# A change to a kernel

A Trainium2 kernel in raw Bass. Each change is traced through the code before it is run; then its result is given, and at the end why.

## The inputs

From the reference program:

~~~python
D_MODEL = 1024
BATCH = 1
SEQ = 256
DEPTH = 1
N_BRANCH = 4
BRANCH_WIDTH = 512
RWKV_HEADS = 8
RWKV_HEAD_DIM = BRANCH_WIDTH // RWKV_HEADS
RWKV_DECAY_RANK = 64
RWKV_ICL_RANK = 64
RWKV_VALUE_RANK = 32
RWKV_GATE_RANK = 128
RWKV_LNX_EPS = 64e-5
HGRN_HEADS = 4
HGRN_HEAD_DIM = BRANCH_WIDTH // HGRN_HEADS
MLSTM_HEADS = 4
MLSTM_HEAD_DIM = BRANCH_WIDTH // MLSTM_HEADS
CHUNK = 64
LRU_BLOCKS = 8
LRU_BLOCK_DIM = BRANCH_WIDTH // LRU_BLOCKS
LRU_C = 8.0
CONV_WIDTH = 4
N_EXPERTS = 32
TOP_K = 4
D_EXPERT = 1024
SWIGLU_LIMIT = 7.0
SWIGLU_ALPHA = 1.702
EXPERT_BLOCK = 128
D_PLE = 256
LN_EPS = 1e-5
NORM_EPS = 1e-6
DEEPNORM_ALPHA = (2 * DEPTH) ** 0.25
DEEPNORM_BETA = (8 * DEPTH) ** -0.25
RWKV_SPLITS = (BRANCH_WIDTH, BRANCH_WIDTH, BRANCH_WIDTH, RWKV_DECAY_RANK, RWKV_ICL_RANK, RWKV_GATE_RANK)
RWKV_COLS = 3 * BRANCH_WIDTH + RWKV_DECAY_RANK + RWKV_ICL_RANK + RWKV_GATE_RANK
HGRN_COLS = 4 * BRANCH_WIDTH
MLSTM_COLS = 4 * BRANCH_WIDTH + 2 * MLSTM_HEADS
def setup_inputs(seed=0):
    out = dict(first_inputs(seed))
    for name, value in second_inputs(seed + 1).items():
        if name != "x":
            out[name + "_2"] = value
    return out
def setup_inputs(seed=0):
    import zlib
    import numpy as np
    out = dict(_drawn_inputs(seed))
    spreads = {}
    factors = {'rwkv_w2': 2.7,
     'rwkv_lnx_b': 3.67,
     'mlstm_conv_b': 3.399,
     'mlstm_i_bias': 200.0,
     'lru_bx': 7.214,
     'lru_ba': 8.0,
     'expert_b_gu': 4.614,
     'expert_b_down': 3.439,
     'ev_a_q_norm_2': 8.0,
     'ev_a_k_norm_2': 8.0,
     'od_c_q_norm_2': 8.0,
     'od_c_k_norm_2': 8.0,
     'od_c_sinks_2': 8.0,
     'od_d_scale_2': 3.005}
    for name, (base, spread) in spreads.items():
        noise = np.random.default_rng([zlib.crc32(name.encode()), seed]).standard_normal(out[name].shape)
        drawn = base * np.exp(spread * noise) if base else spread * noise
        out[name] = jnp.asarray(drawn.astype(out[name].dtype))
    for name, factor in factors.items():
        out[name] = (out[name] * factor).astype(out[name].dtype)
    return out
~~~

## The kernel

This version passes the check below. Parts that the changes do not touch are left out, as marked.

~~~python
from contextlib import ExitStack
import numpy as np
import concourse.bass as bass
from concourse import mybir
F32 = mybir.dt.float32
ALU = mybir.AluOpType
ACT = mybir.ActivationFunctionType
AX = mybir.AxisListType
P = 128
T1 = 256
META = 16
T2 = T1 + META
# ... lines 13 to 22 left out
RC = 16
# ... lines 24 to 94 left out
def constants():
    i = np.arange(P)
    c = {}
    c["eye"] = np.eye(P)
# ... lines 99 to 113 left out
    t = np.arange(T1)
    every = np.ones((P, 1))
    c["restart_rwkv"] = every * (t % RC != 0)
    c["restart_row"] = every * (t != 0)
    pair, tm, col_pair, col_tm = i // RC % 4, i % RC, i[:64] // RC, i[:64] % RC
# ... lines 119 to 124 left out
    levels = [np.eye(P)]
# ... lines 126 to 147 left out
    return {k: np.ascontiguousarray(v, dtype=np.float32) for k, v in c.items()}
CONST_SETS = {"all": ["eye", "ones", "ones_pair"],
# ... lines 150 to 154 left out
              "ret": ["rot", "cos", "sin", "ret_q", "ret_k"], "ret_heads": ["ret_mask", "head_gather", "head_spread"],
              "odd": ["swa_mask", "pool_inv", "pair_gather", "pair_spread"]}
class Signal:
    def __init__(self, sem, count=0):
        self.sem, self.posts, self.takes, self.turn, self.turn_post = sem, count, count, None, None
# ... lines 160 to 162 left out
    def post(self):
        self.posts += 1
        return self.sem, 1
    def take(self, n=1):
        self.takes += n
        return self.sem, self._value(self.takes, self.turn)
    def posted(self):
        return self.sem, self._value(self.posts, self.turn_post)
# ... lines 171 to 173 left out
    def begin(self, i, per, posts=False):
        if posts:
            self.turn_post, self._p0 = (i, per), self.posts
        else:
            self.turn, self._t0 = (i, per), self.takes
    def end(self, times, posts=False):
        if posts:
            per, self.turn_post = self.turn_post[1], None
            assert self.posts - self._p0 == per, (self.sem, "posts", self.posts - self._p0, per)
            self.posts = self._p0 + per * times
# ... lines 184 to 187 left out
def counters(signals):
    return [(q.posts, q.takes) for q in signals]
def set_counters(signals, saved):
    for q, (posts, takes) in zip(signals, saved):
        q.posts, q.takes = posts, takes
class Weights:
    def __init__(self, ring, loaded, used):
        self.ring, self.loaded, self.used, self.at, self.pending, self.turn = ring, loaded, used, 0, None, None
    def take(self, pe, n=1):
        chunk, place = divmod(self.at, CHUNK_TILES)
        slot = chunk % SLOTS
        assert place + n <= CHUNK_TILES
        if place == 0:
            uses = chunk // SLOTS + 1
            if self.turn is not None:
                uses = self.turn[0] * self.turn[1] + uses
            pe.wait_ge(self.loaded[slot], uses * 16)
            assert self.pending is None
            if chunk:
                self.pending = (chunk - 1) % SLOTS
        self.at += n
        return self.ring[:, slot, place * P:(place + n) * P]
# ... lines 210 to 215 left out
def recycle(K):
    K.spare += [(s.sem, s.posts) for s in K.counts if s.takes in (s.start, s.posts)]
    K.counts = []
def matmul(K, out, lhsT, rhs, start, stop, signal=None):
    ins = K.nc.tensor.matmul(out, lhsT, rhs, start=start, stop=stop)
    if signal is not None:
        ins.then_inc(*signal.post())
    elif K.weights.pending is not None:
        ins.then_inc(K.weights.used[K.weights.pending], 1)
        K.weights.pending = None
    return ins
def stream_linear(K, pe, n_out, x, k_tiles, tokens, ready, free, banks=(0, 1, 2, 3), side=None, x_ready=None):
# ... lines 228 to 247 left out
def linker(eng, chain):
    def then(ins):
        ins.then_inc(*chain.post())
        eng.wait_ge(*chain.posted())
    return then
class Norm:
    def __init__(self, K, st, name, x, out, lhsT, count, eps, mean=True, whole=False, banks=(4, 5)):
        self.K, self.x, self.out, self.lhsT, self.count, self.eps, self.mean, self.whole = \
# ... lines 256 to 290 left out
    def dve(self, dve, chain, last):
        K, c = self.K, 1.0 / self.count
        if self.mean:
            dve.drain().then_inc(*self.given.post())
            if self.whole:
                dve.wait_ge(*self.summed.take())
                dve.tensor_scalar(self.rstd[:, :], K.bank[self.banks[0]][:, 0:self.t], c, None, ALU.mult).then_inc(*chain.post())
                dve.wait_ge(*chain.posted())
                mean = self.rstd[:, :].rearrange("p (a t) -> p a t", a=1).to_broadcast([P, self.n, self.t])
                dve.tensor_tensor(out=self.out, in0=self.x, in1=mean, op=ALU.subtract).then_inc(*chain.post())
            else:
                parts = self._parts()
                dve.wait_ge(*self.summed.take(len(parts)))
                for b, i, m in parts:
                    dve.scalar_tensor_tensor(out=flat(self.out[:, i:i + m, :]), in0=K.bank[b][:, 0:m * self.t], scalar=-c,
                                             in1=flat(self.x[:, i:i + m, :]), op0=ALU.mult, op1=ALU.add).then_inc(*chain.post())
            dve.wait_ge(*chain.posted())
# ... lines 308 to 313 left out
        for b, i, m in parts:
# ... lines 315 to 317 left out
            ins.then_inc(*(self.var if (b, i, m) == parts[-1] else chain).post())
        dve.wait_ge(*self.root.take())
        dve.reciprocal(self.rstd[:, :], self.rstd[:, :]).then_inc(*chain.post())
        dve.wait_ge(*chain.posted())
# ... lines 322 to 325 left out
class HeadNorm:
    def __init__(self, K, st, name, n, squares, gather, spread, count, sum_bank, banks):
        self.K, self.n, self.squares, self.gather_by, self.spread_by, self.count, self.sum_bank, self.banks = \
            K, n, squares, gather, spread, count, sum_bank, banks
        self.rows = st.enter_context(K.nc.sbuf_tensor(name + "_head_rms", [HEAD_ROWS, T2], F32))
        self.squared, self.gathered, self.var, self.root, self.inverse, self.ready, self.free, self.chain = \
# ... lines 332 to 359 left out
def end_stage(K):
# ... lines 361 to 369 left out
        act.drain().then_inc(K.stage_done, 1)
        act.wait_ge(K.stage_done, 3 * n)
    @K.block.vector
    def _(dve):
        dve.drain().then_inc(K.stage_done, 1)
        dve.wait_ge(K.stage_done, 3 * n)
# ... lines 376 to 386 stand in the diff
    def _(pool):
        for dst, src in pairs:
            pool.dma_start(dst, src).then_inc(K.small_loaded, 16)
    K.small_loads += len(pairs)
def log_sigmoid(K, st, name, x, out):
    a = st.enter_context(K.nc.sbuf_tensor(name + "_abs", list(x.shape), F32))
# ... lines 393 to 396 left out
    def act_log(act, chain):
        act.wait_ge(*abs_ready.take())
        act.activation(a[:, :], a[:, :], ACT.Exp, scale=-1.0).then_inc(*chain.post())
        act.wait_ge(*chain.posted())
# ... lines 401 to 406 left out
def rwkv_branch(K):
    nc, block, bank, col = K.nc, K.block, K.bank, K.col
    T = T1
    y = K.y_branch[:, 0]
    with ExitStack() as st:
        def sb(name, shape):
            return st.enter_context(nc.sbuf_tensor("rwkv_" + name, shape, F32))
        con = load_constants(K, st, "rwkv")
        w2a2, g2 = sb("w2a2", [P, W]), sb("g2", [P, W])
        load(K, [(w2a2[:, :], K.dram["rwkv_w2a2"]), (g2[:, :], K.dram["rwkv_g2"])])
        loads = 16 * K.small_loads
# ... lines 418 to 425 stand in the diff
        with ExitStack() as middle:
            tw, sg, av, lw, kk, nrm, en = (middle.enter_context(nc.sbuf_tensor("rwkv_" + n, shape, F32)) for n, shape in (
                ("tanh_w", [64, T]), ("sig_g", [P, T]), ("a", [P, 4, T]), ("log_w", [P, 4, T]), ("kk", [P, 4, T]),
                ("kk_norm", [P, 4, T]), ("exp_neg", [P, 4, T])))
        bonus = sq
# ... lines 431 to 487 left out
        def _(dve):
# ... lines 489 to 507 left out
                ins = dve.tensor_tensor_scan(out=lsum[:, q, :], data0=con["restart_rwkv"][:, :], data1=lw[:, q, :],
                                             initial=0.0, op0=ALU.mult, op1=ALU.add)
                then(ins)
            dve.tensor_tensor(out=lprev[:, :, :], in0=lsum[:, :, :], in1=lw[:, :, :], op=ALU.subtract).then_inc(*sums_ready.post())
            for q in range(4):
                then(dve.tensor_scalar(kk[:, q, :], k[:, q, :], col("rwkv_k_k", q), None, ALU.mult))
# ... lines 514 to 520 stand in the diff
            then(dve.reciprocal(nrm[:, :, :], nrm[:, :, :]))
            then(dve.tensor_tensor(out=nrm[:, :, :], in0=kk[:, :, :], in1=nrm[:, :, :], op=ALU.mult))
            dve.wait_ge(*exps_ready.take())
            then(dve.scalar_tensor_tensor(out=at[:, :, :], in0=nrm[:, :, :], scalar=-1.0, in1=lprev[:, :, :], op0=ALU.mult, op1=ALU.mult))
            then(dve.tensor_tensor(out=bt[:, :, :], in0=nrm[:, :, :], in1=av[:, :, :], op=ALU.mult))
            then(dve.tensor_tensor(out=bt[:, :, :], in0=bt[:, :, :], in1=en[:, :, :], op=ALU.mult))
            then(dve.tensor_tensor(out=rt[:, :, :], in0=r, in1=ew[:, :, :], op=ALU.mult))
            then(dve.tensor_tensor(out=kk[:, :, :], in0=r, in1=kt[:, :, :], op=ALU.mult))
# ... lines 529 to 534 left out
            then(dve.tensor_tensor(out=kt[:, :, :], in0=kt[:, :, :], in1=en[:, :, :], op=ALU.mult))
# ... lines 536 to 538 left out
        rwkv_chunks(K, st, con, ops, ew, y)
# ... lines 540 to 557 left out
def rwkv_chunks(K, st, con, ops, ew, y):
    nc, block, bank = K.nc, K.block, K.bank
    NCH, R = T1 // RC, 64
    def sb(name, shape):
        return st.enter_context(nc.sbuf_tensor("rwkv_" + name, shape, F32))
    cur = sb("chunk", [P, 5, R])
    xar = sb("ar_by_pair", [P, 2, 4 * (R + RC)])
    state = sb("state", [P, 4, 64])
    mt_b, mt_k, m_b = sb("mt_b", [P, 2, R]), sb("mt_k", [P, 2, R]), sb("m_b", [P, R])
# ... lines 567 to 569 left out
    x1, x2, x4, x8 = (sb(n, [P, R]) for n in ("x1", "x2", "x4", "x8"))
    rhs, u, y_rows = sb("rhs", [P, 64]), sb("u", [P, 64]), sb("y_rows", [P, 64])
    to_pe, to_dve, rows_ready, rows_sb, y_sb, y_turned, y_done, chain = (
        new_signal(K, "rwc_" + n) for n in ("for_tensor", "for_vector", "rows_ready", "rows_sb", "y_rows", "y_turned", "y_done", "chain"))
    rows_too = rows_sb.reader()
    halves = (slice(0, 64), slice(64, P))
    eye = K.con["eye"]
    def product(out, lhsT, rhs, start=True, stop=True):
# ... lines 578 to 610 stand in the diff
            product(lambda h: bank[1][h, 0:R], lambda h: m2[h, :], lambda h: x1[h, :])
            product(lambda h: bank[2][h, 0:R], lambda h: m2t[h, :], lambda h: m2[h, :])
            product(lambda h: bank[3][h, 0:R], lambda h: m2[h, :], lambda h: m2t[h, :]).then_inc(*to_dve.post())
            v = lambda h: rows_vbk[h, 0, :]
            product(lambda h: bank[6][h, 0:64], lambda h: mt_k[h, 0, :], v, False, True).then_inc(*to_dve.post())
            product(lambda h: bank[7][h, 0:64], lambda h: mt_k[h, 1, :], v, False, False)
            growth = lambda h: bank[5][h, 0:256]
            by = lambda x: lambda h: x[h, :, :].rearrange("p a v -> p (a v)")
            pe.wait_ge(*to_pe.take())
            gate()
            product(lambda h: bank[0][h, 0:R], lambda h: m4t[h, :], lambda h: m4[h, :])
            product(lambda h: bank[1][h, 0:R], lambda h: m4[h, :], lambda h: x2[h, :]).then_inc(*to_dve.post())
            product(growth, lambda h: rows_vbk[h, 2, :], by(v_by), True, False)
# ... lines 624 to 638 stand in the diff
    @block.scalar
    def _(act):
        with act.Fori(0, NCH) as i:
            rows_ready.begin(i, 1)
            y_turned.begin(i, 2)
            y_done.begin(i, 1, posts=True)
            act.wait_ge(*rows_ready.take())
            act.activation(rows_vbk[:, :, :].rearrange("p a v -> p (a v)"), bank[3][:, 0:192], ACT.Copy).then_inc(*rows_sb.post())
            act.wait_ge(*y_turned.take())
            act.activation(y_rows[:, :], bank[7][:, 0:64], ACT.Copy).then_inc(*y_sb.post())
            act.wait_ge(*y_turned.take())
            act.activation(y[:, :, bass.ds(i * RC, RC)], bank[4][:, 0:64].rearrange("p (a t) -> p a t", a=4), ACT.Copy)\
               .then_inc(*y_done.post())
            rows_ready.end(NCH)
            y_turned.end(NCH)
            y_done.end(NCH, posts=True)
    @block.vector
    def _(dve):
        then = linker(dve, chain)
        then(dve.memset(xar[:, :, :], 0.0))
        then(dve.memset(state[:, :, :], 0.0))
# ... lines 660 to 676 stand in the diff
            dve.wait_ge(*rows_too.take())
            dve.tensor_tensor(out=v_by[:, :, :], in0=by_pair(rows_vbk[:, 0, :]), in1=pair, op=ALU.mult)
            dve.tensor_tensor(out=x1[:, :], in0=mt_b[:, 0, :], in1=con["rwkv_one"][:, :], op=ALU.add)
            dve.wait_ge(*to_dve.take())
            dve.tensor_copy(m2[:, :], bank[0][:, 0:R])
            dve.tensor_copy(m2t[:, :], bank[1][:, 0:R]).then_inc(*to_pe.post())
            dve.wait_ge(*to_dve.take())
            dve.tensor_tensor(out=x2[:, :], in0=x1[:, :], in1=bank[1][:, 0:R], op=ALU.add)
            dve.tensor_copy(m4[:, :], bank[2][:, 0:R])
            dve.tensor_copy(m4t[:, :], bank[3][:, 0:R]).then_inc(*to_pe.post())
            dve.wait_ge(*to_dve.take())
            dve.tensor_copy(rhs[:, :], bank[6][:, 0:64])
# ... lines 689 to 703 stand in the diff
        dve.wait_ge(*y_done.posted())
def hgrn_branch(K):
    nc, block, bank, col = K.nc, K.block, K.bank, K.col
    T = T1
    y = K.y_branch[:, 1]
    with ExitStack() as st:
        def sb(name, shape):
            return st.enter_context(nc.sbuf_tensor("hgrn_" + name, shape, F32))
        con = load_constants(K, st, "hgrn")
# ... lines 713 to 721 left out
        v_ready, v_free, inputs = new_signal(K, "hg_v_ready"), new_signal(K, "hg_v_free"), new_signal(K, "hg_inputs")
# ... lines 723 to 729 left out
        def _(pe):
            stream_linear(K, pe, 12, lambda kt: K.x[:, kt, 0:T], DT, T, z_ready, z_free)
            stream_tokens(K, pe, lambda kt: K.x[:, kt, :], [(0, P), (P, P)], 4, v_ready, v_free, (4, 5))
            for level in range(9):
                pe.wait_ge(*level_ready.take())
                if level < 8:
                    for h in range(4):
                        for b in range(2):
                            at = h * T + b * P
                            ins = nc.tensor.matmul(bank[(2 * h + b) // 4 + 2 * (level % 2)][:, (2 * h + b) % 4 * P:(2 * h + b) % 4 * P + P],
                                                   kl[:, at:at + P], ql[:, at:at + P], start=True, stop=True)
# ... lines 741 to 746 left out
            for h in range(4):
                o = bank[4 + h // 2][:, h % 2 * T:(h % 2 + 1) * T]
                cols = slice(h * P, (h + 1) * P)
# ... lines 750 to 755 left out
        def _(act):
# ... lines 757 to 764 left out
            act.activation(flat(k[:, :, :]), flat(f[:, :, :]), ACT.Sigmoid, scale=-1.0).then_inc(*inputs.post())
# ... lines 766 to 787 left out
        def _(dve):
# ... lines 789 to 792 left out
            dve.wait_ge(*inputs.take())
# ... lines 794 to 835 left out
def mlstm_branch(K):
    nc, block, bank, col = K.nc, K.block, K.bank, K.col
    T = T1
    y = K.y_branch[:, 2]
    with ExitStack() as st:
        def sb(name, shape):
            return st.enter_context(nc.sbuf_tensor("mlstm_" + name, shape, F32))
        con = load_constants(K, st, "mlstm")
        wg, gb = sb("w_gates", [P, DT, 8]), sb("gate_bias", [4, 2])
        load(K, [(wg[:, :, :], K.dram["mlstm_w_gates"]), (gb[:, :], K.dram["mlstm_gate_bias"])])
# ... lines 846 to 867 left out
        def _(pe):
            def side(n):
                if n == 3:
                    pe.wait_ge(K.small_loaded, loads)
                    for f in range(2):
                        for kt in range(DT):
                            ins = nc.tensor.matmul(bank[6 + f][0:4, 0:T], wg[:, kt, 4 * f:4 * f + 4], K.x[:, kt, 0:T],
                                                   start=kt == 0, stop=kt == DT - 1)
                        ins.then_inc(*gate_ready.post())
            stream_linear(K, pe, 12, lambda kt: K.x[:, kt, 0:T], DT, T, z_ready, z_free, side=side)
            pe.wait_ge(*rows_ready.take())
            for b in range(2):
                nc.tensor.transpose(bank[2][:, 4 * b:4 * b + 4], gs[:, b * P:(b + 1) * P], K.con["eye"][0:4, 0:4])
# ... lines 881 to 884 left out
            stream_tokens(K, pe, lambda kt: K.x[:, kt, :], [(0, P), (P, P)], 4, v_ready, v_free, (0, 1))
# ... lines 886 to 978 left out
def lru_branch(K):
    nc, block, bank, col = K.nc, K.block, K.bank, K.col
    T = T1
    y = K.y_branch[:, 3]
    with ExitStack() as st:
        def sb(name, shape):
            return st.enter_context(nc.sbuf_tensor("lru_" + name, shape, F32))
        wx = sb("wx_wa", [P, 8, P])
        load(K, [(wx[:, :, :], K.dram["lru_w"])])
# ... lines 988 to 1000 left out
        def _(pe):
            def gate(j):
                if j >= 4:
                    pe.wait_ge(*g_free.take())
                nc.tensor.matmul(bank[4 + j % 4][:, 0:T], wx[:, j, :], xc[:, j % 4, :], start=True, stop=True).then_inc(*g_ready.post())
            def side(n):
# ... lines 1007 to 1009 left out
                if n >= 12:
                    gate(n - 12)
            stream_linear(K, pe, 8, lambda kt: K.x[:, kt, 0:T], DT, T, z_ready, z_free, side=side)
            for j in range(4, 8):
                gate(j)
# ... lines 1015 to 1060 left out
def merge(K):
    nc, block, bank, col = K.nc, K.block, K.bank, K.col
    T = T1
    with ExitStack() as st:
        def sb(name, shape):
            return st.enter_context(nc.sbuf_tensor("merge_" + name, shape, F32))
        gate, prod = sb("gate", [P, 2, T]), sb("product", [P, 2, T])
# ... lines 1068 to 1092 left out
        def _(act):
            for i in range(4 * DT):
# ... lines 1095 to 1097 left out
                act.activation(gate[:, i % 2, :], bank[i % 2][:, 0:T], ACT.Sigmoid).then_inc(*g_sb.post())
# ... lines 1099 to 1101 left out
        def _(dve):
            then = linker(dve, link)
            for i in range(4 * DT):
# ... lines 1105 to 1108 left out
                dve.tensor_tensor(out=dst, in0=bank[2 + i % 2][:, 0:T], in1=gate[:, i % 2, :], op=ALU.mult).then_inc(*b_free.post())
# ... lines 1110 to 1127 left out
def router_and_ple(K):
    nc, block, bank = K.nc, K.block, K.bank
    T = T1
    with ExitStack() as st:
        def sb(name, shape):
            return st.enter_context(nc.sbuf_tensor("router_" + name, shape, F32))
        rw, rb = sb("w", [P, DT, NE]), sb("bias", [P, NE])
        p_in, bd = sb("p", [P, 2, T]), sb("b_down", [NE, D])
        load(K, [(rw[:, :, :], K.dram["router_w"]), (rb[:, :], K.dram["router_b"]), (p_in[:, :, :], K.dram["p"]),
# ... lines 1137 to 1143 left out
        con = load_constants(K, st, "router")
# ... lines 1145 to 1161 left out
                        ins = nc.tensor.transpose(bank[4 + half][:, k * P:(k + 1) * P], K.x[:, 4 * half + k, b * P:(b + 1) * P], K.con["eye"][:, :])
# ... lines 1163 to 1165 left out
            nc.tensor.matmul(bank[6][:, 0:NE], con["before"][:, :], K.chosen[:, 0, 0:NE], start=True, stop=True)
            nc.tensor.matmul(bank[6][:, NE:2 * NE], K.con["ones"][:, :], K.chosen[:, 0, 0:NE], start=True, stop=False)
            nc.tensor.matmul(bank[6][:, NE:2 * NE], con["before"][:, :], K.chosen[:, 1, 0:NE], start=False, stop=True)
# ... lines 1169 to 1173 left out
                ins = nc.tensor.transpose(bank[4][0:NE, b * P:(b + 1) * P], K.gates_rows[:, b, 0:NE], K.con["eye"][:, :])
# ... lines 1175 to 1232 left out
def experts(K):
    nc, block, bank = K.nc, K.block, K.bank
    T, S, HW = T1, SLOTS_SMALL, D // 2
    with ExitStack() as st:
        def sb(name, shape):
            return st.enter_context(nc.sbuf_tensor("expert_" + name, shape, F32))
        con = load_constants(K, st, "experts")
        bgu = sb("b_gu", [NE, 2 * D])
        load(K, [(bgu[:, :], K.dram["expert_b_gu"])])
# ... lines 1242 to 1246 left out
        gate, sg, h = sb("gate_part", [P, 4, HW]), sb("sigmoid", [P, 4, HW]), sb("hidden", [P, 4, HW])
# ... lines 1248 to 1252 left out
        assert K.weights.at % (CHUNK_TILES * SLOTS) == 0
        LINKS = 6
        rows = (slice(0, S), slice(S, 2 * S))
        def both(eng, i, signals, body):
            tokens = eng.value_load(K.load_of[0:1, bass.ds(i, 1)], min_val=0, max_val=T)
            saved, at, pending = counters(signals), K.weights.at, K.weights.pending
# ... lines 1259 to 1262 left out
            if eng is nc.tensor:
                K.weights.at, K.weights.pending = at, pending
# ... lines 1265 to 1288 left out
        def _(pe):
            eye = K.con["eye"][:, :]
# ... lines 1291 to 1296 left out
            def turn_next(pe):
                pe.wait_ge(*xs_sb.take())
                for j in range(4):
                    ins = nc.tensor.transpose(bank[4][:, j * P:(j + 1) * P], xs[:, j * P:(j + 1) * P], eye)
                ins.then_inc(*xt_ready.post())
            def few(pe):
# ... lines 1303 to 1307 left out
                for b in range(2):
                    nc.tensor.transpose(bank[2][:, b * P:(b + 1) * P], spread[:, b, :, :].rearrange("p a s -> p (a s)"), eye)
                gather_next(pe)
                pe.wait_ge(*h_ready.take())
                for j in range(4):
                    ins = nc.tensor.transpose(bank[5][:, j * P:(j + 1) * P], h[:, 0, j * P:(j + 1) * P], eye)
# ... lines 1314 to 1322 left out
            def many(pe):
# ... lines 1324 to 1331 left out
                for b in range(2):
                    for k in range(DT):
                        ins = nc.tensor.transpose(bank[2 * b + k // 4][:, k % 4 * P:(k % 4 + 1) * P], h[:, 2 * b + k // 4, k % 4 * P:(k % 4 + 1) * P], eye)
# ... lines 1335 to 1344 left out
            with pe.Fori(0, NE) as i:
                for q, n in taken:
                    q.begin(i, n)
# ... lines 1348 to 1352 left out
            K.weights.at += EXPERT_TILES * (NE - 1)
        @block.scalar
        def _(act):
# ... lines 1356 to 1358 left out
            def few(act):
                act.wait_ge(*gate_sb.take())
                act.activation(sg[:, 0, :], gate[:, 0, :], ACT.Sigmoid, scale=1.702).then_inc(*sig_ready.post())
# ... lines 1362 to 1366 left out
            def many(act):
                act.wait_ge(*gate_sb.take())
                act.activation(flat(sg[:, :, :]), flat(gate[:, :, :]), ACT.Sigmoid, scale=1.702).then_inc(*sig_ready.post())
# ... lines 1370 to 1380 left out
            with act.Fori(0, NE) as i:
                for q, n in taken:
                    q.begin(i, n)
# ... lines 1384 to 1387 left out
        def _(dve):
# ... lines 1389 to 1391 left out
            def even_out(dve, before):
                while link.posts < before + LINKS:
                    dve.memset(pad[:, link.posts - before:link.posts - before + 1], 0.0).then_inc(*link.post())
# ... lines 1395 to 1398 left out
            def select_next(dve, e):
                dve.tensor_copy(sel[:, :], K.con["eye"][0:NE, e].to_broadcast([NE, P])).then_inc(*sel_ready.post())
            def few(dve, e, after):
                before = link.posts
# ... lines 1403 to 1408 left out
                dve.tensor_scalar(gate[:, 0, :], bank[0][:, :], 7.0, None, ALU.min).then_inc(*gate_sb.post())
                dve.wait_ge(*sig_ready.take())
                then(dve.tensor_tensor(out=gate[:, 0, :], in0=gate[:, 0, :], in1=sg[:, 0, :], op=ALU.mult))
                dve.wait_ge(*up_ready.take())
                then(dve.tensor_scalar(h[:, 0, :], bank[1][:, :], 7.0, -7.0, ALU.min, ALU.max))
                dve.scalar_tensor_tensor(out=h[:, 0, :], in0=h[:, 0, :], scalar=1.0, in1=gate[:, 0, :], op0=ALU.add, op1=ALU.mult)\
# ... lines 1415 to 1425 left out
            def many(dve, e, after):
                before = link.posts
# ... lines 1428 to 1430 left out
                for n in range(4):
                    ins = dve.tensor_scalar(gate[:, n, :], bank[n][:, :], 7.0, None, ALU.min)
                ins.then_inc(*gate_sb.post())
                dve.wait_ge(*sig_ready.take())
                then(dve.tensor_tensor(out=flat(gate[:, :, :]), in0=flat(gate[:, :, :]), in1=flat(sg[:, :, :]), op=ALU.mult))
# ... lines 1436 to 1439 left out
                dve.scalar_tensor_tensor(out=flat(h[:, :, :]), in0=flat(h[:, :, :]), scalar=1.0, in1=flat(gate[:, :, :]), op0=ALU.add, op1=ALU.mult)\
# ... lines 1441 to 1452 left out
            pick_next(dve, slice(0, 1))
            select_next(dve, slice(0, 1))
            dve.wait_ge(*gathered.take())
            dve.tensor_copy(xs[:, :], bank[3][:, :]).then_inc(*xs_sb.post())
            with dve.Fori(0, NE) as i:
                e, after = bass.ds(i, 1), bass.ds(i + 1, 1)
                for q, n in taken:
                    q.begin(i, n)
                link.begin(i, LINKS, posts=True)
# ... lines 1462 to 1465 left out
                link.end(NE, posts=True)
    end_stage(K)
def second_norm(K):
    nc, block, bank, col = K.nc, K.block, K.bank, K.col
    with ExitStack() as st:
        ln = Norm(K, st, "l2", K.acc[:, :, :], K.acc[:, :, :], K.con["ones"][:, :], D, 1e-5, whole=True)
        link, normed = new_signal(K, "l2_dve_chain"), new_signal(K, "l2_normed")
        load(K, [(K.x[:, :, 0:META], K.dram["meta"])])
# ... lines 1474 to 1476 left out
        def _(pe):
            for j in range(DT):
                for b in range(2):
                    ins = nc.tensor.transpose(bank[j // 2][:, j % 2 * T1 + b * P:j % 2 * T1 + (b + 1) * P], K.moe[:, b, j * P:(j + 1) * P],
                                              K.con["eye"][:, :])
# ... lines 1482 to 1509 left out
        self.K = K
# ... lines 1511 to 1540 left out
def swiglu(K, gain, layer, last=False):
    nc, block, bank = K.nc, K.block, K.bank
    T = T2
    name = f"{gain[:4]}_{layer}"
    with ExitStack() as st:
        def sb(n, shape):
            return st.enter_context(nc.sbuf_tensor(name + n, shape, F32))
# ... lines 1548 to 1591 left out
class Attention:
    def __init__(self, K, st, name, q, k, v, mask, out, sink=None):
        self.K, self.q, self.k, self.v, self.mask, self.out, self.sink = K, q, k, v, mask, out, sink
        sb = lambda n, s: st.enter_context(K.nc.sbuf_tensor(name + n, s, F32))
# ... lines 1596 to 1598 left out
        self.s_ready, self.max_ready, self.e_ready, self.p_ready, self.t_ready, self.pt_ready, self.o_ready, self.o_free, self.chain, self.ac = \
# ... lines 1600 to 1603 left out
    def tensor(self, pe):
        K, nc, bank = self.K, self.K.nc, self.K.bank
# ... lines 1606 to 1609 left out
        def values(n):
# ... lines 1611 to 1615 left out
            for kt, (k0, kn) in enumerate(Q3):
                ins = nc.tensor.matmul(bank[4 + n % 2][r:r + 64, 0:qn], self.v(h, kt)[0:kn, :], self.pt[0:kn, n % 2, kt, 0:qn],
                                       start=kt == 0, stop=kt == 2)
# ... lines 1619 to 1621 left out
        for n, (h, qt, q0, qn) in enumerate(all_turns):
            pe.wait_ge(*self.p_ready.take())
            for kt, (k0, kn) in enumerate(Q3):
                ins = nc.tensor.transpose(bank[2 + n % 2][0:kn, kt * P:kt * P + qn], self.p[0:qn, n % 2, k0:k0 + kn], K.con["eye"][0:qn, 0:qn])
# ... lines 1626 to 1632 left out
    def scalar(self, act):
        K, bank = self.K, self.K.bank
        all_turns = self.turns()
        def turned(n):
# ... lines 1637 to 1641 left out
            else:
                for kt in range(2):
                    act.activation(self.pt[:, b, kt, 0:qn], bank[2 + b][:, kt * P:kt * P + qn], ACT.Copy)
# ... lines 1645 to 1655 left out
    def vector(self, dve):
        K, bank = self.K, self.K.bank
        then = linker(dve, self.chain)
# ... lines 1659 to 1690 left out
def even_mixer(K):
    nc, block, bank, col = K.nc, K.block, K.bank, K.col
    T = T2
    with ExitStack() as outer:
        def sb(st, name, shape):
            return st.enter_context(nc.sbuf_tensor("even_" + name, shape, F32))
        y = sb(outer, "y", [P, 12, T])
# ... lines 1698 to 1706 stand in the diff
            heads = HeadNorm(K, st, "ev", 8, y[:, 4:12], con["pair_gather"], con["pair_spread"], 64, 6, (4, 5))
            wiw = sb(early, "w_iw", [P, DT, 8])
            load(K, [(wiw[:, :, :], K.dram["ev_w_iw"]), (gains[:, :], K.dram["ev_gains"])])
            loads = 16 * K.small_loads
            hn, iq = sb(early, "hn", [P, DT, T]), sb(early, "iq_ik", [P, 5, T])
# ... lines 1712 to 1717 left out
            attn = Attention(K, st, "dsa", lambda h: aqk[64 * (h % 2):64 * (h % 2) + 64, h // 2, :],
                             lambda h: aqk[64 * (h % 2):64 * (h % 2) + 64, 4 + h // 2, :],
                             lambda h, kt: av[:, kt, 64 * h:64 * h + 64], lambda qt: score[:, qt, :], y)
            @block.tensor
            def _(pe):
                def index_scores(n):
# ... lines 1724 to 1726 left out
                    rr = slice(64 * (h % 2), 64 * (h % 2) + 64)
# ... lines 1728 to 1806 left out
        retention(K, ret_con, bq, bg, bv, y)
        out_projection(K, "ev", y, 12)
def retention(K, con, bqk, bg, bv, y):
    nc, block, bank = K.nc, K.block, K.bank
    T = T2
    with ExitStack() as st:
        def sb(name, shape):
            return st.enter_context(nc.sbuf_tensor("ret_" + name, shape, F32))
        rotation_loads = 16 * K.small_loads
        con = dict(con, **load_constants(K, st, "ret_heads"))
# ... lines 1817 to 1819 left out
        r_ready, r_free, rotated, s_ready, s_sb, o_ready, o_free, link, normed = \
            (new_signal(K, "re_" + n) for n in ("turned", "turned_read", "rotated", "scores_ready", "scores_sb", "out_ready", "out_free", "chain", "normed"))
# ... lines 1822 to 1825 left out
        def _(pe):
# ... lines 1827 to 1834 left out
            def scores(h):
                rr = slice(64 * (h % 2), 64 * (h % 2) + 64)
# ... lines 1837 to 1892 left out
    block, bank = K.block, K.bank
# ... lines 1894 to 1910 left out
def odd_mixer(K):
    nc, block, bank, col = K.nc, K.block, K.bank, K.col
    T = T2
    with ExitStack() as st:
        def sb(name, shape):
            return st.enter_context(nc.sbuf_tensor("odd_" + name, shape, F32))
        con = load_constants(K, st, "odd")
        gains, sinks, dmix = sb("gains", [P, 2]), sb("sinks", [P, 8]), sb("d_mix", [P, 4, P])
        load(K, [(gains[:, :], K.dram["od_gains"]), (sinks[:, :], K.dram["od_sinks"]), (dmix[:, :, :], K.dram["od_mix"])])
# ... lines 1920 to 1927 left out
        z_ready, z_free, v_ready, v_free, link = (new_signal(K, "od_" + n) for n in ("z_ready", "z_free", "v_ready", "v_free", "chain"))
# ... lines 1929 to 1931 left out
        attn = Attention(K, st, "swa", lambda h: cqk[64 * (h % 2):64 * (h % 2) + 64, h // 2, :],
                         lambda h: cqk[64 * (h % 2):64 * (h % 2) + 64, 4 + h // 4, :],
                         lambda h, kt: cv[:, kt, 64 * (h // 4):64 * (h // 4) + 64],
# ... lines 1935 to 2000 left out
SMALL = {"rwkv_w2a2": (P, W), "rwkv_g2": (P, W), "mlstm_w_gates": (P, DT, 8), "mlstm_gate_bias": (4, 2), "lru_w": (P, 8, P),
         "router_w": (P, DT, NE), "router_b": (P, NE), "p": (P, 2, T1), "expert_b_down": (NE, D), "expert_b_gu": (NE, 2 * D), "meta": (P, DT, META),
         "ev_w_iw": (P, DT, 8), "ev_gains": (P, 2), "od_gains": (P, 2), "od_sinks": (P, 8), "od_mix": (P, 4, P)}
def build(nc, upto=len(STAGES)):
    K = Kernel()
    K.nc = nc
# ... lines 2007 to 2009 left out
    x_in = dram("x_t", (P, DT, T1))
    cols_in = dram("columns", (P, N_COLS))
    K.dram = {n: dram("in_" + n, s) for n, s in SMALL.items()}
    K.const_dram = {n: dram("const_" + n, v.shape) for n, v in constants().items()}
    out = dram("out_t", (P, DT, T1), "ExternalOutput")
    with ExitStack() as ctx:
        def sb(name, shape):
            return ctx.enter_context(nc.sbuf_tensor(name, shape, F32))
        sem = lambda name: ctx.enter_context(nc.semaphore(name))
        K.new_semaphore, K.spare, K.counts = sem, [], []
        K.bank = [ctx.enter_context(nc.psum_tensor(f"bank{i}", [P, 512], F32)) for i in range(8)]
        ring = sb("weight_ring", [P, SLOTS, CHUNK_TILES * P])
        K.x = sb("x", [P, DT, T2])
        K.cols = sb("columns_sb", [P, N_COLS])
        K.col = lambda name, j: K.cols[:, COL_AT[name] + j:COL_AT[name] + j + 1]
        loaded = [sem(f"weights_loaded{i}") for i in range(SLOTS)]
        used = [sem(f"weights_used{i}") for i in range(SLOTS)]
        K.weights = Weights(ring, loaded, used)
        K.small_loaded, K.small_loads = sem("small_loaded"), 0
        K.x_loaded, K.cols_loaded, K.stage_done, stored = sem("x_loaded"), sem("cols_loaded"), sem("stage_done"), sem("stored")
        K.stages = 0
        K.rms = RmsOfX(K, ctx)
        K.block = ctx.enter_context(nc.Block())
        @K.block.sync
        def _(sp):
            sp.dma_start(K.x[:, :, 0:T1], x_in).then_inc(K.x_loaded, 16)
# ... lines 2036 to 2038 left out
            with sp.Fori(1, K_ROUNDS[0]) as i:
                for slot in range(SLOTS):
                    sp.wait_ge(used[slot], i)
                    sp.dma_start(ring[:, slot, :], stream[bass.ds(i * SLOTS + slot, 1), :, :].rearrange("a p n -> (a p) n"))\
                        .then_inc(loaded[slot], 16)
        K.con = {c: sb("c_" + c, [P, K.const_dram[c].shape[1]]) for c in CONST_SETS["all"]}
        load(K, [(K.con[c][:, :], K.const_dram[c]) for c in CONST_SETS["all"]])
        with ExitStack() as first:
            K.y_branch = first.enter_context(nc.sbuf_tensor("y_branches", [P, 4, WT, T1], F32))
            for s in STAGES[:min(upto, 5)]:
                s(K)
        with ExitStack() as moe:
            K.gates = moe.enter_context(nc.sbuf_tensor("gates", [NE, T1], F32))
# ... lines 2052 to 2055 left out
            K.acc = moe.enter_context(nc.sbuf_tensor("moe_sum", [P, DT, T1], F32))
# ... lines 2057 to 2067 left out
def layout(inputs):
    a = {k: np.asarray(v) for k, v in inputs.items()}
    kt = lambda w: w.reshape(-1, P, w.shape[-1]).transpose(1, 0, 2)
# ... lines 2071 to 2075 left out
    at = 0
    for name, idx, ks, cols, order in tile_groups():
        w = src[name] if name in src else a[name] if idx is None else a[name][idx]
        for c0 in range(0, 1):
# ... lines 2080 to 2084 left out
            for q, (k, c) in enumerate(seq):
                t = at + q
                stream[t // CHUNK_TILES, :, t % CHUNK_TILES, :] = w[k * P:(k + 1) * P, c:c + P]
            at += n
    arrays = {"weight_stream": stream.reshape(N_CHUNKS, P, CHUNK_TILES * P)}
    arrays["x_t"] = a["x"][0].T.reshape(DT, P, T1).transpose(1, 0, 2)
    arrays["columns"] = np.concatenate([a[n].reshape(-1, P).T for n, _ in COLUMNS], 1)
    small = {
        "rwkv_w2a2": np.concatenate([a["rwkv_w2"][0], a["rwkv_a2"][0]], 0), "rwkv_g2": a["rwkv_g2"][0],
        "mlstm_w_gates": kt(a["w_in_first"][:, 1792 + 2048 + 2048:1792 + 2048 + 2056]),
        "mlstm_gate_bias": np.stack([a["mlstm_i_bias"][0], a["mlstm_f_bias"][0]], 1),
        "router_w": kt(a["router_w"][0]), "router_b": np.broadcast_to(a["router_b"][0], (P, NE)),
        "p": a["p"][0, 0].T.reshape(2, P, T1).transpose(1, 0, 2), "expert_b_down": a["expert_b_down"][0],
        "expert_b_gu": a["expert_b_gu"][0],
        "meta": a["meta_tokens_2"].T.reshape(DT, P, META).transpose(1, 0, 2),
        "ev_w_iw": kt(ev[:, 2112:2120]),
# ... lines 2101 to 2110 left out
    arrays.update({"in_" + n: v for n, v in small.items()})
    arrays.update({"const_" + n: v for n, v in constants().items()})
    return {k: np.ascontiguousarray(v) for k, v in arrays.items()}
def kernel(**inputs):
# ... lines 2115 to 2117 left out
    arrays = layout(inputs)
# ... lines 2119 to 2121 left out
    return np.ascontiguousarray(y.transpose(1, 0, 2).reshape(D, T1).T.reshape(1, T1, D))
~~~

## The check

Each version is built for the chip and then run in the instruction-level simulator with its race detector on. The run must end, and the outputs must be finite and agree with the reference within bounds. A version can fail by a data race, a semaphore race, a deadlock, NaN or inf, wrong values, a read of memory that it has not written, or a refusal by the build. The simulator fills memory that was never written with NaN and refuses most reads of bytes that still belong to an earlier tile. The race detector takes semaphore waits and drains, with what follows from them, as order. Queue order serves between TensorE's matmuls and transposes, except in the row-tile case below; on another engine it does not order a compute instruction's write after an earlier compute instruction's read, whatever the distance. It also counts as data races, when nothing orders them, two engines on one PSUM bank and 32-partition quadrant, reads included; two matmuls from different row tiles of one tiling mode into one bank and quadrant; and two Pool instructions in which different Q7 cores both read or both write the same 16 partitions, the cores being counted from each operand's start partition. A wait on an engine's compute instruction covers its earlier compute instructions. Most reads of SBUF or PSUM bytes last written under another tensor's name are refused, padding included.

## Change 1, to the kernel above

~~~diff
--- before.py
+++ after.py
@@ -376,11 +376,16 @@
     @K.block.gpsimd
     def _(pool):
         pool.wait_ge(K.stage_done, 3 * n)
-def load_constants(K, st, name):
+def constant_buffers(K, st, name):
     out = {}
     for c in CONST_SETS[name]:
         out[c] = st.enter_context(K.nc.sbuf_tensor(f"c_{name}_{c}", [P, K.const_dram[c].shape[1]], F32))
-    load(K, [(out[c][:, :], K.const_dram[c]) for c in CONST_SETS[name]])
+    return out
+def fill_constants(K, out):
+    load(K, [(buffer[:, :], K.const_dram[c]) for c, buffer in out.items()])
+def load_constants(K, st, name):
+    out = constant_buffers(K, st, name)
+    fill_constants(K, out)
     return out
 def load(K, pairs):
     @K.block.gpsimd
@@ -418,8 +423,8 @@
         zs = sb("shifted", [P, 14, T])
         g, lsum, lprev, sq = (sb(n, [P, 4, T]) for n in ("g", "log_sum", "log_prev", "kk_sq"))
         ew = lsum
-        ops = sb("chunk_inputs", [P, 5, 4, T])
-        at, rt, bt, kt = (ops[:, n] for n in range(4))
+        ops = sb("chunk_inputs", [P, 5, 4, T + RC])
+        at, rt, bt, kt = (ops[:, n, :, 0:T] for n in range(4))
         with ExitStack() as early:
             z = early.enter_context(nc.sbuf_tensor("rwkv_z", [P, 14, T + 1], F32))
             diff = early.enter_context(nc.sbuf_tensor("rwkv_diff", [P, T], F32))
@@ -514,7 +519,7 @@
             dve.tensor_tensor(out=sq[:, :, :], in0=kk[:, :, :], in1=kk[:, :, :], op=ALU.mult).then_inc(*sq_ready.post())
             for q in range(4):
                 then(dve.tensor_scalar(kt[:, q, :], av[:, q, :], -1.0, col("rwkv_k_a", q), ALU.add, ALU.mult))
-            then(dve.tensor_copy(ops[:, 4], v))
+            then(dve.tensor_copy(ops[:, 4, :, 0:T], v))
             then(dve.scalar_tensor_tensor(out=kt[:, :, :], in0=kt[:, :, :], scalar=1.0, in1=k, op0=ALU.add, op1=ALU.mult))
             dve.wait_ge(*nrm_ready.take())
             then(dve.tensor_scalar(nrm[:, :, :], nrm[:, :, :], 1e-12, None, ALU.max))
@@ -578,33 +583,37 @@
         for h in halves:
             ins = nc.tensor.matmul(out(h), lhsT(h), rhs(h), start=start, stop=stop)
         return ins
-    def gate():
-        nc.tensor.matmul(bank[0][0:32, 511:512], eye[:, 0:32], eye[:, 0:1], start=True, stop=True)
+    def gate(b=0):
+        nc.tensor.matmul(bank[b][0:32, 511:512], eye[:, 0:32], eye[:, 0:1], start=True, stop=True)
     @block.tensor
     def _(pe):
-        with pe.Fori(0, NCH) as i:
-            to_pe.begin(i, 7)
-            rows_sb.begin(i, 1)
-            y_sb.begin(i, 1)
-            pe.wait_ge(*to_pe.take())
+        def products_of_inputs():
             gate()
             ar = lambda h: cur[h, 0:2, :].rearrange("p a n -> p (a n)")
             product(lambda h: bank[0][h, 0:2 * R], lambda h: cur[h, 2, :], ar)
             product(lambda h: bank[1][h, 0:2 * R], lambda h: cur[h, 3, :], ar)
             product(lambda h: bank[2][h, 0:R], lambda h: cur[h, 0, :], lambda h: cur[h, 2, :]).then_inc(*to_dve.post())
+        def rows_by_step():
             for n, x in enumerate((4, 2, 3)):
                 ins = product(lambda h: bank[3][h, n * 64:(n + 1) * 64], lambda h: cur[h, x, :], lambda h: eye[h, h])
             ins.then_inc(*rows_ready.post())
+        pe.wait_ge(*to_pe.take())
+        products_of_inputs()
+        rows_by_step()
+        with pe.Fori(0, NCH) as i:
+            to_pe.begin(i, 7)
+            rows_sb.begin(i, 1)
+            y_sb.begin(i, 1)
             of_state = lambda a, p, first: product(lambda h: bank[6 + a][h, 0:64], lambda h: xar[h, a, p * R:(p + 1) * R],
                                                    lambda h: state[h, p, :], first, False)
-            for p in range(4):
-                of_state(1, p, p == 0)
             pe.wait_ge(*to_pe.take())
             gate()
             product(lambda h: bank[0][h, 0:R], lambda h: mt_b[h, 0, :], lambda h: m_b[h, :])
             product(lambda h: bank[1][h, 0:R], lambda h: m_b[h, :], lambda h: mt_b[h, 0, :]).then_inc(*to_dve.post())
             for p in range(4):
                 of_state(0, p, p == 0)
+            for p in range(4):
+                of_state(1, p, p == 0)
             pe.wait_ge(*to_pe.take())
             pe.wait_ge(*rows_sb.take())
             gate()
@@ -624,15 +633,17 @@
             pe.wait_ge(*to_pe.take())
             gate()
             product(lambda h: bank[1][h, 0:R], lambda h: m8[h, :], lambda h: x4[h, :]).then_inc(*to_dve.post())
+            pe.wait_ge(*to_pe.take(2))
+            gate()
+            product(lambda h: bank[6][h, 0:64], lambda h: x8[h, :], lambda h: rhs[h, :]).then_inc(*to_dve.post())
+            products_of_inputs()
             pe.wait_ge(*to_pe.take())
             gate()
-            product(lambda h: bank[6][h, 0:64], lambda h: x8[h, :], lambda h: rhs[h, :]).then_inc(*to_dve.post())
-            pe.wait_ge(*to_pe.take())
-            gate()
+            product(lambda h: bank[7][h, 0:64], lambda h: mt_b[h, 1, :], lambda h: u[h, :], False, True).then_inc(*y_turned.post())
             product(growth, lambda h: rows_vbk[h, 1, :], by(u_by), False, True).then_inc(*to_dve.post())
-            product(lambda h: bank[7][h, 0:64], lambda h: mt_b[h, 1, :], lambda h: u[h, :], False, True).then_inc(*y_turned.post())
+            rows_by_step()
             pe.wait_ge(*y_sb.take())
-            gate()
+            gate(4)
             product(lambda h: bank[4][h, 0:64], lambda h: y_rows[h, :], lambda h: eye[h, h]).then_inc(*y_turned.post())
             for q in (to_pe, rows_sb, y_sb):
                 q.end(NCH)
@@ -660,17 +671,19 @@
         pair = con["rwkv_pair"][:, :].rearrange("p (a v) -> p a v", a=4)
         def by_pair(x):
             return x.rearrange("p (a v) -> p a v", a=1).to_broadcast([P, 4, 64])
-        with dve.Fori(0, NCH) as i:
-            to_dve.begin(i, 8)
-            rows_too.begin(i, 1)
-            chain.begin(i, 2, posts=True)
-            now = bass.ds(i * RC, RC)
+        then(dve.memset(ops[:, :, :, T1:T1 + RC], 0.0))
+        def inputs(now):
             for a in range(2):
                 own = xar[:, a, :].rearrange("p (a n) -> p a n", a=4)[:, :, 0:RC]
                 dve.tensor_copy(own, ops[:, a, :, now])
             dve.tensor_copy(cur[:, :, :].rearrange("p n (q t) -> p (n q) t", t=RC),
                             ops[:, :, :, now].rearrange("p n q t -> p (n q) t")).then_inc(*to_pe.post())
-            dve.wait_ge(*to_dve.take())
+        inputs(slice(0, RC))
+        dve.wait_ge(*to_dve.take())
+        with dve.Fori(0, NCH) as i:
+            to_dve.begin(i, 8)
+            rows_too.begin(i, 1)
+            chain.begin(i, 3, posts=True)
             then(dve.tensor_tensor(out=flat(mt_b[:, :, :]), in0=bank[0][:, 0:2 * R], in1=con["rwkv_before"][:, :], op=ALU.mult))
             dve.tensor_tensor(out=flat(mt_k[:, :, :]), in0=bank[1][:, 0:2 * R], in1=con["rwkv_before"][:, :], op=ALU.mult)
             dve.tensor_tensor(out=m_b[:, :], in0=bank[2][:, 0:R], in1=con["rwkv_after"][:, :], op=ALU.mult).then_inc(*to_pe.post())
@@ -689,15 +702,16 @@
             dve.wait_ge(*to_dve.take())
             dve.tensor_tensor(out=x4[:, :], in0=x2[:, :], in1=bank[1][:, 0:R], op=ALU.add)
             dve.tensor_copy(m8[:, :], bank[0][:, 0:R]).then_inc(*to_pe.post())
+            inputs(bass.ds(i * RC + RC, RC))
             dve.wait_ge(*to_dve.take())
             dve.tensor_tensor(out=x8[:, :], in0=x4[:, :], in1=bank[1][:, 0:R], op=ALU.add).then_inc(*to_pe.post())
             dve.wait_ge(*to_dve.take())
             dve.tensor_copy(u[:, :], bank[6][:, 0:64])
             dve.tensor_tensor(out=u_by[:, :, :], in0=by_pair(bank[6][:, 0:64]), in1=pair, op=ALU.mult).then_inc(*to_pe.post())
-            dve.wait_ge(*to_dve.take())
+            dve.wait_ge(*to_dve.take(2))
             then(dve.tensor_tensor(out=flat(state[:, :, :]), in0=flat(state[:, :, :]), in1=bank[5][:, 0:256], op=ALU.add))
             decay = ew[:, :, bass.ds(i * RC + RC - 1, 1)].to_broadcast([P, 4, 64])
-            dve.tensor_tensor(out=state[:, :, :], in0=state[:, :, :], in1=decay, op=ALU.mult)
+            then(dve.tensor_tensor(out=state[:, :, :], in0=state[:, :, :], in1=decay, op=ALU.mult))
             to_dve.end(NCH)
             rows_too.end(NCH)
             chain.end(NCH, posts=True)
@@ -1698,9 +1712,10 @@
         bq = sb(outer, "bq_bk", [P, 8, T])
         bg = sb(outer, "bg", [P, 8, T])
         bv = sb(outer, "bv", [P, 3, D])
-        ret_con = load_constants(K, outer, "ret")
+        ret_con = constant_buffers(K, outer, "ret")
         with ExitStack() as st:
             con = load_constants(K, st, "even")
+            fill_constants(K, ret_con)
             early = ExitStack()
             score, gains = sb(st, "score", [P, 3, T]), sb(st, "gains", [P, 2])
             aqk, av = sb(st, "aq_ak", [P, 8, T]), sb(st, "av", [P, 3, W])
~~~

### Trace

1. Hunks.
- H1: `load_constants` splits into `constant_buffers` and `fill_constants`; same tensors, `K.small_loaded`.
- H2: `ops` becomes `[P, 5, 4, 272]`; `at, rt, bt, kt` are views `0:T`.
- H3: the copy of `v` goes to `ops[:, 4, :, 0:T]`.
- H4: `gate(b)`; a PE prologue (one `to_pe` take, banks 0-3, posts `to_dve`, `rows_ready`); `of_state(1)` (bank 7) moves behind `of_state(0)`.
- H5: `to_pe.take(2)`; input products and row transposes move to the trip's end; the last bank 7 product moves before the growth; `gate(4)`.
- H6: DVE memset of `ops[..., 256:272]`, prologue `inputs(slice(0, RC))`, `chain` 3 per trip.
- H7: `inputs` for chunk i+1, `to_dve.take(2)`, `then` on the decay.
- H8: the `ret` loads are issued after the `even` loads.

2. `ops`. The memset covers `[128, 5, 4, 16]` and is chained by `then`. Trip 15 reads `ds(256, 16)`, columns 256..271, inside 272 and written under `chunk_inputs`. The merge `(n q)` has steps 1088 = 4 × 272, so it is regular. Growth is 5 × 4 × 16 × 4 = 1280 bytes per partition; the total cannot be formed.

3. `to_pe`. The prologue post is 1. DVE posts in trip i, base b = 1 + 7i: `m_b` b+1, `m2t` b+2, `m4t` b+3, `m8` b+4, `inputs` b+5, `x8` b+6, `u_by` b+7. PE takes 1, 1, 1, 1, 2, 1 = 7, and `take(2)` is b+6. Trip 0: 2, 3, 4, 5, 7, 8; trip 15 ends at 113 on both sides.

4. `to_dve`. PE posts in trip i, base c = 1 + 8i: `m2` c+1, `x2` c+2, bank 6 c+3, `m4` c+4, `m8·x4` c+5, `x8·rhs` c+6, input products c+7, growth c+8. DVE takes six singles, then `take(2)` = c+8. `chain`: the `mt_b` link, the state add, the decay: 3, as declared. Is there a cycle? PE at b+6 needs DVE past c+5, posted before that wait; DVE at c+8 needs PE past b+7, posted after c+6. No cycle.

5. `rows_ready`. PE posts 1 in the prologue and i+2 at the end of trip i; ACT takes i+1. The 17th post is never taken. `recycle` keeps `if s.takes in (s.start, s.posts)`; 16 is neither, so the semaphore is not reused. Can post i+2 overtake ACT's wait for i+1? PE first passes `pe.wait_ge(*rows_sb.take())`, posted by the copy after that wait. `rows_ready` has no PE `begin(posts=True)`, and `to_dve` has none either, so the counts come from the takers.

6. `cur` and `xar` overwritten by `inputs(i+1)`, just after DVE's wait c+4. PE reads `xar` in `of_state(0)` and `of_state(1)`, issued after c+1 and before c+2; matmuls complete in program order (the Trainium skill, PSUM — Partial Sum Buffer), so c+2 covers them. PE reads `cur` in the input products (c-1) and `rows_by_step`, both in trip i-1 or the prologue, hence before c+1. PE's next reads of `cur` follow b+6, which covers b+5. The next `xar` read follows the next trip's first take.

7. `state`. PE's reads sit before c+2, and the DVE add waits for c+8. The decayed state is read in trip i+1 after b+8, the `m_b` post. DVE issues that only after `then` on the decay has waited, so `of_state(1)` in its new place is ordered.

8. Banks 0-2. The input products follow b+6. DVE's reads before it: bank 0 by `m8` (b+4), bank 1 by `x8` (b+6), bank 2 by `m4` (b+3). DVE reads the new products after c+8 (prologue: value 1). Between c+7 and those reads PE runs `gate()` on bank 0 after b+7: it precedes c+8, writes column 511 and clears only bits, so columns 0:128 keep their data. The last gate runs after c+8, while DVE may read bank 0 quadrant 0 for `mt_b`; it now targets bank 4. Bank 4's other user is ACT's copy of trip i-1, earlier on ACT than the `y_sb` post that PE has just taken.

9. Bank 3. `rows_by_step` of trip i follows b+7, covering DVE's `m4t` read (b+3), and follows `rows_sb` i+1, covering ACT's copy. The next PE write to bank 3 waits for `rows_sb` i+2. DVE's `m4t` read follows c+2, after that wait.

10. `rows_vbk`, overwritten by ACT after `rows_ready` i+2. PE's last read is `product(growth, rows_vbk[h, 1, :], ...)`, issued before `rows_by_step`. DVE's `v_by` read precedes post b+2. ACT reaches the copy only after both `y_turned` takes of trip i. Every reader is behind the post.

11. Bank 7. `of_state(1, 0, True)` in trip i follows PE's `y_sb` wait of trip i-1, the end of ACT's read. The group order is `of_state(1)` with start, `mt_k[h, 1]·v`, `mt_b[h, 1]·u` with stop, with no other start on bank 7. After the `y_turned` post ACT reads bank 7 while PE writes banks 5 and 3. `mt_b` and `mt_k` are rewritten after c+8, which now follows the bank 7 product in PE order. Bank 6 and `u` are read by DVE while PE writes banks 0-2 only.

12. Row tiles. Each `product` writes half h of a bank from row tile h, so a bank and quadrant sees one row tile in that mode. The gates use 128 rows into partitions 0:32, another tiling mode, in banks 0 and 4. No new pair of row tiles meets.

13. Prologue and tail. Before: the first trip began with `inputs`, a `to_pe` take, a gate and these products; the prologue repeats that order. The waits ahead of `rwkv_chunks` are left out. In the tail the zero chunk gives finite zeros in banks 0-3, never read; the final `y_turned` post follows them on PE, and `dve.wait_ge(*y_done.posted())` covers it.

14. H8. The allocation order is unchanged. `loads = 16 * K.small_loads` is still taken after the `ret`, `even`, `wiw` and `gains` loads, so the total is the same; `rotation_loads` in `retention` is larger or equal and counts them too. All DMAs share `small_loaded`; lines 1712-1717, which might issue further loads, are left out. The Pool wait in `end_stage` precedes both sets of loads.

15. Weighing. Counts agree at 7, 8 and 3 per trip, the padding is written, and each moved access has an ordering wait. The riskiest new access is DVE's overwrite of `xar` and `cur` in `inputs(bass.ds(i * RC + RC, RC))`, closed by the `to_dve` takes c+2 to c+4 before it; next is the last gate, closed by `gate(4)` behind `pe.wait_ge(*y_sb.take())`. The remaining risk lies in lines left out (SBUF total, signal helpers). The version is expected to pass.

Verdict before the run: it passes the check (chance of passing: 77 in 100).

### Result

The version passed the check.

## Why change 1 passed

A near version failed with a data race:

~~~text
PsumBankConflict: PSUM bank conflict (core 0): DVE READ(bank0) and the earlier PE WRITE(bank0) both use PSUM bank 0, partitions 0-31, and nothing orders them: the earlier instruction is PE instruction #205 and engine DVE is only synchronized with PE instructions through #198.
Prior Instruction I-606 :  PE Matmult wait:S[rwc_y_rows]>=R[PE_tmp_548] out=[dt.float32@bank0_set+511:[[512, 32], [1, 1]]] in=[dt.float32@c_eye_set:[[128, 128], [1, 1]], dt.float32@c_eye_set:[[128, 128], [1, 32]]] start_tensor_calc=True stop_tensor_calc=True tile_size=(128, 32) tile_position=(0, 0) 
[cut]
~~~

From that version to this one:

~~~diff
--- before.py
+++ after.py
@@ -377,9 +377,14 @@
     def _(pool):
         pool.wait_ge(K.stage_done, 3 * n)
-def load_constants(K, st, name):
+def constant_buffers(K, st, name):
     out = {}
     for c in CONST_SETS[name]:
         out[c] = st.enter_context(K.nc.sbuf_tensor(f"c_{name}_{c}", [P, K.const_dram[c].shape[1]], F32))
-    load(K, [(out[c][:, :], K.const_dram[c]) for c in CONST_SETS[name]])
+    return out
+def fill_constants(K, out):
+    load(K, [(buffer[:, :], K.const_dram[c]) for c, buffer in out.items()])
+def load_constants(K, st, name):
+    out = constant_buffers(K, st, name)
+    fill_constants(K, out)
     return out
 def load(K, pairs):
@@ -579,6 +584,6 @@
             ins = nc.tensor.matmul(out(h), lhsT(h), rhs(h), start=start, stop=stop)
         return ins
-    def gate():
-        nc.tensor.matmul(bank[0][0:32, 511:512], eye[:, 0:32], eye[:, 0:1], start=True, stop=True)
+    def gate(b=0):
+        nc.tensor.matmul(bank[b][0:32, 511:512], eye[:, 0:32], eye[:, 0:1], start=True, stop=True)
     @block.tensor
     def _(pe):
@@ -639,5 +644,5 @@
             rows_by_step()
             pe.wait_ge(*y_sb.take())
-            gate()
+            gate(4)
             product(lambda h: bank[4][h, 0:64], lambda h: y_rows[h, :], lambda h: eye[h, h]).then_inc(*y_turned.post())
             for q in (to_pe, rows_sb, y_sb):
@@ -1708,7 +1713,8 @@
         bg = sb(outer, "bg", [P, 8, T])
         bv = sb(outer, "bv", [P, 3, D])
-        ret_con = load_constants(K, outer, "ret")
+        ret_con = constant_buffers(K, outer, "ret")
         with ExitStack() as st:
             con = load_constants(K, st, "even")
+            fill_constants(K, ret_con)
             early = ExitStack()
             score, gains = sb(st, "score", [P, 3, T]), sb(st, "gains", [P, 2])
~~~

The closest place to a break is the last gate of each trip in `rwkv_chunks`. DVE's `to_dve.take(2)` is met by the growth product's post; DVE then updates `state` and opens the next trip by reading `bank[0][:, 0:2 * R]` for `mt_b`. PE meanwhile runs `rows_by_step()`, waits for `y_sb` and issues the gate, and no DVE wait before that read covers that matmul.

In the near version this was `gate()`, writing `bank[0][0:32, 511:512]`. The message names that write: `wait:S[rwc_y_rows]`, `bank0_set+511`, partitions 0-31. DVE is ordered through #198 and the gate is #205; the six matmuls of `rows_by_step` fit between. The DVE reader is cut from the message and is likely the `mt_b` multiply.

The rule comes from the Trainium skill, PSUM — Partial Sum Buffer: two engines on one bank and 32-partition quadrant collide even at disjoint columns. The message agrees.

In the original kernel the same `gate()` was safe because DVE read bank 0 only after a `to_dve` take for input products issued after that gate. Moving those products ahead removed the order.

`gate(4)` keeps it right: the printed chunk loop has no DVE access to bank 4, and ACT's copy of the previous trip precedes the `y_sb` post that PE has just taken. A chip run: not run.

The trace in hindsight. Step 8 decided it: it placed the last gate after c+8, saw DVE reading bank 0 quadrant 0 then, and closed it by the move to bank 4. One detail of step 11 is false: DVE does not read `u`; it reads bank 6 and writes `u`, which PE then reads. The order that step argues still holds. The counts recompute: 7 `to_pe` and 8 `to_dve` per trip, 113 at trip 15, 17 `rows_ready` posts against 16 takes, 1280 bytes. Step 15 ranked the gate second to the `xar` and `cur` overwrite; the near run failed at the gate. Steps 2, 5, 13 and 14 rested on left-out lines: the SBUF total, the signal helpers, the waits ahead of the prologue, possible further loads. The pass settles those for the build and the simulator.

To carry over. When products are pipelined into the previous trip of a loop, list every PE write issued after the post that the reader waits for, dummy matmuls included, and check each by PSUM bank and quadrant rather than by column against the reader's first reads of the next trip.
